# A change to a kernel

A Trainium2 kernel in raw Bass. Each change is traced through the code before it is run; then its result is given, and at the end why.

## The inputs

From the reference program:

~~~python
D_MODEL = 1024
BATCH = 1
SEQ = 256
DEPTH = 2
N_A_LAYERS = DEPTH // 2
N_B_LAYERS = DEPTH - N_A_LAYERS
LRU_WIDTH = D_MODEL
LRU_HEADS = 8
LRU_BLOCK = LRU_WIDTH // LRU_HEADS
CONV_WIDTH = 4
LRU_C = 8.0
ATTN_HEADS = 16
ATTN_HEAD_DIM = 64
ATTN_WIDTH = ATTN_HEADS * ATTN_HEAD_DIM
Q_BLOCK = 128
PEER_HEADS = 8
PEER_NKEYS = 128
PEER_EXPERTS = PEER_NKEYS * PEER_NKEYS
PEER_TOPK = 16
PEER_QDIM = 256
PEER_HALF = PEER_QDIM // 2
PEER_CHUNK = 128
PLE_DIM = 256
EPS = 1e-6
DEPTH_2 = 1
D_ATTN = D_MODEL // 2
HEAD_DIM_A = 64
N_HEADS_A = D_ATTN // HEAD_DIM_A
DILATED_PAIRS = ((128, 1), (512, 4), (2048, 16))
D_REC = D_MODEL - D_ATTN
HGRN_EXPAND = 128
N_HEADS_R = D_REC // HGRN_EXPAND
HEAD_DIM_R = D_REC // N_HEADS_R
HGRN_CHUNK = 32
D_FORGET = N_HEADS_R * HGRN_EXPAND
D_IN = 3 * D_ATTN + 2 * D_FORGET + 2 * D_REC
N_EXPERTS = 32
TOP_K = 4
D_FF = D_MODEL
SWIGLU_LIMIT = 7.0
SWIGLU_ALPHA = 1.702
MOE_BLOCK = 128
_drawn_inputs = setup_inputs
def setup_inputs(seed=0):
    out = dict(first_inputs(seed))
    for name, value in second_inputs(seed + 1).items():
        if name != "x":
            out[name + "_2"] = value
    return out
def setup_inputs(seed=0):
    import zlib
    import numpy as np
    out = dict(_drawn_inputs(seed))
    spreads = {}
    factors = {'a_b_r': 5.425,
     'a_b_i': 5.209,
     'norm_ffn': 2.799,
     'norm_ple': 4.641,
     'hgrn_lb_2': 3.028,
     'hgrn_norm_w_2': 2.674,
     'g_post_ffn_2': 3.97,
     'b_router_2': 2.669,
     'b_gu_2': 8.0,
     'b_down_2': 8.0}
    for name, (base, spread) in spreads.items():
        noise = np.random.default_rng([zlib.crc32(name.encode()), seed]).standard_normal(out[name].shape)
        drawn = base * np.exp(spread * noise) if base else spread * noise
        out[name] = __import__('jax').numpy.asarray(drawn.astype(out[name].dtype))
    for name, factor in factors.items():
        out[name] = (out[name] * factor).astype(out[name].dtype)
    return out
~~~

## The kernel

This version passes the check below. Parts that the changes do not touch are left out, as marked.

~~~python
from contextlib import ExitStack
import numpy as np
import concourse.bass as bass
from concourse import mybir
F32 = mybir.dt.float32
F32R = mybir.dt.float32r
U32 = mybir.dt.uint32
I32 = mybir.dt.int32
ALU = mybir.AluOpType
ACT = mybir.ActivationFunctionType
AX = mybir.AxisListType
P = 128
T = 256
TT = T // P
D = 1024
KC = D // P
EPS = 1e-6
HEADS = 16
PH = 8
NK = 128
TOPK = 16
E2 = 32
DIL_HEADS = 8
# ... lines 24 to 41 stand in the diff
CAP = 64
# ... lines 43 to 61 stand in the diff
        "ada0", "ada1", "ada2", "ada3", "ada4", "ada5")
V = {n: i for i, n in enumerate(VECS)}
C_MASK, C_TRI, C_ONES, C_NEG, C_CNT, C_REC, C_RESET = 0, 384, 512, 640, 1024, 1408, 1536
C_IOTA32, C_ECOL, C_END = 1792, 1824, 1832
def constant_tables():
# ... lines 67 to 72 left out
    def count(q0, k0):
# ... lines 74 to 82 left out
    iota = np.tile(np.arange(32, dtype=np.float32), (P, 1))
    small = np.concatenate([np.eye(P, dtype=np.float32), np.tile(np.arange(P, dtype=np.float32), (P, 1))], 1)
    ecol = np.tile(np.arange(P, dtype=np.float32)[:, None], (1, 8))
    late = np.concatenate([mask, tri, one, neg, cnt, rec, reset, iota, ecol], 1)
# ... lines 87 to 94 stand in the diff
    with ExitStack() as ctx:
        def sb(name, shape, dt=F32):
            return ctx.enter_context(nc.sbuf_tensor(name, shape, dt))
        def sem(name):
            return ctx.enter_context(nc.semaphore(name))
        ring = sb("ring", [P, RING, SLOT])
        big = sb("big", [P, 32768])
        def region(at, *shape):
            n = int(np.prod(shape))
            v = big[:, at:at + n]
            if len(shape) == 2:
                return v.rearrange("p (a b) -> p a b", a=shape[0])
            if len(shape) == 3:
                return v.rearrange("p (a b c) -> p a b c", a=shape[0], b=shape[1])
# ... lines 109 to 119 stand in the diff
        vecs = sb("vecs", [P, len(VECS), 8])
        ss = sb("ss", [P, 2])
# ... lines 122 to 135 stand in the diff
        ci = sb("ci", [P, TOPK], U32)
        cab = sb("cab", [P, 2, TOPK], U32)
        cabf = sb("cabf", [P, 2, TOPK])
        tiny = sb("tiny", [P, 16, 8])
        psum = ctx.enter_context(nc.psum_tensor("psum", [P, 8, 512], F32))
# ... lines 141 to 158 stand in the diff
        lru = [region(8448 + 2048 * i, KC, T) for i in range(6)]
        gate_sb = region(2048, TT, D)
        ple_t = region(4096, TT, D)
# ... lines 162 to 172 left out
        row = region(2048, D)
# ... lines 174 to 214 left out
        nth = region(11936, BLOCKS)
# ... lines 216 to 221 left out
        S = region(14144, TT, CAP)
# ... lines 223 to 234 left out
        rankT = region(20480, T)
        gT = region(20736, T)
# ... lines 237 to 247 stand in the diff
        x_loaded = sem("x_loaded")
        small_loaded = sem("small_loaded")
        var_ready, std_ready, hs_ready = sem("var_ready"), sem("std_ready"), sem("hs_ready")
        turned, xT_ready = sem("turned"), sem("xT_ready")
# ... lines 252 to 261 stand in the diff
        o_done, o_taken = sem("o_done"), sem("o_taken")
        cond_sig, cond_ready, diag_ready, row_done, row_taken = (
            sem("cond_sig"), sem("cond_ready"), sem("diag_ready"), sem("row_done"), sem("row_taken"))
        mod_turned = sem("mod_turned")
        silu_sig, silu_taken = sem("silu_sig"), sem("silu_taken")
        da_done, da_in, da_exp, da_p, da_turned, da_copied, da_o, da_taken = [sem(f"dil_{n}") for n in (
            "scores", "max", "exp", "probs", "turned", "copied", "out", "taken")]
        lb_in, lb_sig, f_ready, logf_ready, b_ready, eb_ready, kd_ready = [sem(f"rec_{n}") for n in (
            "lb_in", "lb_sig", "f", "logf", "b", "exp", "kd")]
        kdt_done, kdt_taken, am_done, am_taken, delta_done, state_ready, ro_done = [sem(f"rec_{n}") for n in (
            "kdt_done", "kdt_taken", "am_done", "am_taken", "delta_done", "state", "out")]
        moe_loaded, logits_done, gexp2_in, gexp2_out, g_ready, gT_done, gT_ready, bd_done, act_ready, sig_ready = [
            sem(f"moe_{n}") for n in ("loaded", "logits", "exp_in", "exp_out", "gates", "gates_turned", "gatesT",
                                      "bias_out", "act", "sigmoid")]
        w_loaded = [sem(f"moe_w{i}") for i in range(HALVES)]
# ... lines 277 to 280 left out
        gate_up_done, gate_taken, gather_done, x_taken, S_ready, SG_ready, E_ready = [sem(f"moe_{n}") for n in (
            "gate_up", "gate_taken", "gather_done", "x_taken", "onehot", "gates_onehot", "bias_onehot")]
        turn_done, actT_taken, actT_taken2, sgt_done, sgt_taken, out_taken, moe_done = [sem(f"moe_{n}") for n in (
            "act_turned", "act_taken", "act_taken2", "sg_turned", "sg_taken", "out_taken", "done")]
        member_ready, ranks_done = sem("moe_member"), sem("moe_ranks")
        y_ready, out_stored = sem("y_ready"), sem("out_stored")
        block = ctx.enter_context(nc.Block())
        @block.sync
        def _(sp):
            sp.dma_start(h[:], d["x"][0].rearrange("(a p) d -> p a d", p=P)).then_inc(x_loaded, 16)
            def half(n, f, src, words=SLOT):
                at = f * words // 2
                sp.dma_start(ring[:, n % RING, at:at + words // 2], src[:, at:at + words // 2]).then_inc(
                    loaded[2 * (n % RING) + f], 16)
# ... lines 295 to 322 stand in the diff
            load(FIRST["a_gates"], d["a_gates"], words=16 * P)
            plain("a_out", d["a_out"])
# ... lines 325 to 333 left out
            sp.wait_ge(tile_done, ENDS[FIRST["mix_out"]])
            for r in range(2):
                sp.dma_start(wring[r], w[0, r]).then_inc(w_loaded[r], 16)
            sp.wait_ge(tile_done, ENDS[FIRST["mix_out"] + 1])
# ... lines 338 to 341 left out
            with sp.Fori(0, n - 1) as i:
                sp.wait_ge(cell_ready, i + 1)
                sp.sem_inc(cell_seen, 1)
                e = sp.value_load(cell[0:1, 0:1], min_val=0, max_val=E2 - 1)
                sp.drain().then_inc(cell_taken, 1)
                for r in range(HALVES):
                    sp.wait_ge(w_free, i * HALVES + (r + 1))
                    sp.dma_start(wring[r], w[e, r]).then_inc(w_loaded[r], 16)
            sp.sem_inc(cell_taken, 2)
            sp.wait_ge(y_ready, TT)
            sp.dma_start(d["out"][0].rearrange("(a p) d -> p a d", p=P), hs).then_inc(out_stored, 16)
            sp.wait_ge(out_stored, 16)
        @block.tensor
        def _(pe):
            def slot_in(n, extra=0, halves=(0, 1)):
                for f in halves:
# ... lines 358 to 364 stand in the diff
                w = slot_in(n, extra).rearrange("p (k f) -> p k f", k=KC)
                m = ENDS[n] - 2
                for t in range(2):
# ... lines 368 to 373 left out
                    mm.then_inc(tile_done, 1)
            def tokens(stage, s, lhs, free=bank_free, extra=0, n=None):
# ... lines 376 to 378 left out
                for t in range(TT):
# ... lines 380 to 383 left out
                    mm.then_inc(tile_done, 1)
            def turn(i, src=hs):
                pe.wait_ge(hs_ready, 2 * (i + 1))
                for b in range(4):
                    for k in range(2):
                        for t in range(TT):
                            c = (2 * b + k) * P
# ... lines 391 to 403 stand in the diff
            for s in range(4):
                features("a_in", s, xT)
            w = slot_in(FIRST["a_gates"])
            m = tile0("a_gates")
            for g in range(8):
# ... lines 409 to 414 left out
                mm.then_inc(tile_done, 1)
# ... lines 416 to 418 left out
            def peer(l, i):
                turn(i)
                pe.wait_ge(xT_ready, 4 * (i + 1) + 4 * l)
# ... lines 422 to 425 left out
                pe.wait_ge(act_took, TILE_NTH[m - 1])
                for g in range(8):
                    bank_free(m + g)
                    for f in range(4):
                        j = 4 * (g % 4) + f
# ... lines 431 to 500 stand in the diff
                for s in range(2):
                    tokens(f"ple_gate{l}", s, xT)
# ... lines 503 to 505 left out
                for g in range(4):
# ... lines 507 to 510 left out
                    mm.then_inc(tile_done, 1)
# ... lines 512 to 514 left out
            pe.wait_ge(xT_ready, 20)
# ... lines 516 to 630 left out
            for c in range(7):
# ... lines 632 to 638 left out
                if c in (2, 6):
                    t = c // 4
                    pe.wait_ge(state_ready, 4 * (c + 1))
                    for a in range(REC_HEADS):
                        o = psum[:, 6 + t, a * P:(a + 1) * P]
                        pe.matmul(o, am[:, a, t, :], vr[:, t, a * P:(a + 1) * P], start=True, stop=False,
                                  skip_group_check=True)
# ... lines 646 to 760 left out
        def _(act):
            act.dma_start(small[:], d["small"]).then_inc(small_loaded, 16)
            act.dma_start(vecs[:], d["vecs"]).then_inc(small_loaded, 16)
            def tile_in(m, plus=0):
                act.wait_ge(tile_done, plus + (m + 1))
                return psum[:, m % 3, :]
            def root(i):
                act.wait_ge(var_ready, i + 1)
# ... lines 769 to 781 stand in the diff
            m = tile0("a_in")
            for g in range(4):
                act.activation(gy[:, 2 * g:2 * g + 2, :], two(tile_in(m + g)), ACT.Gelu_apprx_tanh).then_inc(act_took, 1)
            act.wait_ge(pads_ready, 1)
            for g in range(4, 8):
                act.activation(xb[:, 2 * g - 8:2 * g - 6, 3:3 + T], two(tile_in(m + g)), ACT.Copy).then_inc(act_took, 1)
            m = tile0("a_gates")
            for g in range(8):
                x = tile_in(m + g)
                for f in range(2):
                    j = 2 * g + f
                    i = act.activation(lru[j // 8][:, j % 8, :], x[:, f * T:(f + 1) * T], ACT.Sigmoid,
                                       bias=V8("b_r" if j < 8 else "b_i")[:, j % 8:j % 8 + 1])
                i.then_inc(act_took, 1)
# ... lines 796 to 802 left out
            def peer(l, i):
                root(i)
                m = tile0(f"peer_q{l}")
                for g in range(8):
                    act.activation(qT[:, 2 * g:2 * g + 2, :], two(tile_in(m + g)), ACT.Copy).then_inc(act_took, 1)
                m = tile0(f"peer_keys{l}")
# ... lines 809 to 868 stand in the diff
                m = tile0(f"ple_gate{l}")
                for g in range(4):
                    act.activation(gate_sb[:, g % 2, (g // 2) * 512:(g // 2 + 1) * 512], tile_in(m + g),
                                   ACT.Sigmoid).then_inc(act_took, 1)
# ... lines 873 to 876 left out
            for g in range(4):
                act.activation(kT[:, 2 * g:2 * g + 2, :], two(tile_in(m + g)), ACT.Copy).then_inc(act_took, 1)
            for g in range(4, 8):
                act.activation(v_sb[:, g % 2, (g - 4) // 2 * 512:(g - 4) // 2 * 512 + 512], tile_in(m + g),
                               ACT.Copy).then_inc(act_took, 1)
# ... lines 882 to 965 left out
        def _(dve):
            def tile_in(m, plus=0):
                dve.wait_ge(tile_done, plus + (m + 1))
                return psum[:, m % 3, :]
            def two(x):
                return x.rearrange("p (a b) -> p a b", a=2)
# ... lines 972 to 985 left out
            def gains(i, gain, gain2=None, shift=None):
                for b in range(4):
# ... lines 988 to 993 left out
                    if shift is None:
                        j.then_inc(xT_ready, 1)
                if gain2 is not None:
                    dve.drain().then_inc(xT_ready, 4)
                if shift is not None:
                    dve.drain()
# ... lines 1000 to 1012 stand in the diff
            dve.drain()
# ... lines 1014 to 1078 left out
            add_to_residual("a_out")
            def peer(l, i):
# ... lines 1081 to 1099 stand in the diff
                    yield 1
# ... lines 1101 to 1114 stand in the diff
                    dve.drain()
                    yield 1
# ... lines 1117 to 1127 stand in the diff
                    for half in range(2):
                        w = work if half else cand
                        dve.tensor_tensor(w, iota16.unsqueeze(1).to_broadcast([P, TOPK, TOPK]),
                                          cabf[:, half, :].unsqueeze(2).to_broadcast([P, TOPK, TOPK]), ALU.is_equal)
                    dve.drain()
                    yield 1
                    for half in range(2):
                        w = work if half else cand
                        dve.tensor_tensor(w, w, sif[:, half, :].unsqueeze(1).to_broadcast([P, TOPK, TOPK]),
                                          ALU.mult)
# ... lines 1138 to 1234 stand in the diff
                scaled()
                gains(i, V8(f"norm_ple{l}"))
                m = tile0(f"ple_proj{l}")
                dve.wait_ge(act_took, TILE_NTH[m - 1])
# ... lines 1239 to 1522 left out
            with dve.Fori(0, n) as i:
# ... lines 1524 to 1543 left out
                dve.tensor_copy(E, sel[:, bass.ds(i + 1, 1)].to_broadcast([P, CAP])).then_inc(E_ready, 1)
# ... lines 1545 to 1547 left out
                dve.tensor_copy(cell[0:1, :], experts_of[0:1, bass.ds(i + 2, 1)]).then_inc(cell_ready, 1)
# ... lines 1549 to 1552 left out
            spread(4, rf)
            scales(10, acc)
# ... lines 1555 to 1589 stand in the diff
            pool.dma_start(bgu[0:E2, :], d["bgu"]).then_inc(moe_loaded, 16)
            pool.dma_start(bdn[0:E2, :], d["bdn"]).then_inc(moe_loaded, 16)
# ... lines 1592 to 1599 left out
def kernel(**inputs):
# ... lines 1601 to 1611 left out
    out["a_gates"] = np.ascontiguousarray(
        np.concatenate([a["a_w_r"][0], a["a_w_i"][0]], 0).transpose(1, 0, 2)).reshape(P, 16 * P)
    out["a_out"] = _columns(a["a_w_out"][0])
# ... lines 1615 to 1624 stand in the diff
    out["pT"] = np.ascontiguousarray(a["p"].reshape(2, T, 2, P).transpose(0, 3, 2, 1))
    out["kv"] = _columns(a["w_kv"])
# ... lines 1627 to 1645 left out
~~~

## The check

Each version is built for the chip and then run in the instruction-level simulator with its race detector on. The run must end, and the outputs must be finite and agree with the reference within bounds. A version can fail by a data race, a semaphore race, a deadlock, NaN or inf, wrong values, a read of memory that it has not written, or a refusal by the build. The simulator fills memory that was never written with NaN and refuses most reads of bytes that still belong to an earlier tile.

## Change 1, to the kernel above

~~~diff
--- before.py
+++ after.py
@@ -24,18 +24,21 @@
 REC_HEADS = 4
 CHUNK = 32
 RING = 2
-UNIT = 512
-UNITS = 8
-PARTS = 3
 SLOT = 4096
+ROWS = 12
+ROW = 2 * D
+PAIRS = PH * TT
+PICKS = PAIRS * TOPK
+BATCH = 4
+DIAGS = 8
 NEG = -3.0e38
 SC = 0.125
 STREAM = (
     ("a_in", 4, "AA"), ("a_gates", 1, "A" * 8), ("a_out", 2, "DD"),
-    ("peer_q0", 4, "AA"), ("peer_keys0", 1, "A" * 8), ("peer_u0", 32, "AA"), ("peer_v0", 32, "--"),
+    ("peer_q0", 4, "AA"), ("peer_keys0", 1, "A" * 8),
     ("ple_gate0", 2, "AA"), ("ple_proj0", 1, "DDDD"),
     ("kv", 4, "AA"), ("bq", 2, "AA"), ("bo", 2, "DD"),
-    ("peer_q1", 4, "AA"), ("peer_keys1", 1, "A" * 8), ("peer_u1", 32, "AA"), ("peer_v1", 32, "--"),
+    ("peer_q1", 4, "AA"), ("peer_keys1", 1, "A" * 8),
     ("ple_gate1", 2, "AA"), ("ple_proj1", 1, "DDDD"),
     ("ada", 12, "D"), ("mix_in", 7, ("AA", "AA", "AA", "DD", "AA", "AA", "DD")), ("mix_out", 2, "DD"),
 )
@@ -43,19 +46,17 @@
 BLOCKS = E2 + T * 4 // CAP
 HALVES = 12
 def stream_plan():
-    first, ends, engine, nth, unit = {}, [], [], [], {}
-    count = {"A": 0, "D": 0, "-": 0}
+    first, ends, engine, nth = {}, [], [], []
+    count = {"A": 0, "D": 0}
     for stage, slots, who in STREAM:
         first[stage] = len(ends)
-        if stage.startswith(("peer_u", "peer_v")):
-            unit[stage] = UNITS * 32 * len(unit)
         for s in range(slots):
             for e in (who[s] if isinstance(who, tuple) else who):
                 count[e] += 1
                 engine.append(e)
                 nth.append(count[e])
             ends.append(len(engine))
-    return first, ends, engine, nth, unit
+    return first, ends, engine, nth
 VECS = ("norm_mix0", "norm_mix1", "kv_norm", "norm_ffn0", "norm_ffn1", "norm_ple0", "norm_ple1", "final_norm",
         "conv0", "conv1", "conv2", "conv3", "conv_b", "b_r", "b_i", "lam",
         "g_pre_mix", "g_post_mix", "g_pre_ffn", "g_post_ffn", "mix_norm", "c", "lb",
@@ -87,8 +88,7 @@
     assert late.shape[1] == C_END
     return small, late
 def build(nc, d):
-    FIRST, ENDS, TILE_ENGINE, TILE_NTH, FIRST_UNIT = stream_plan()
-    SPLIT = {FIRST[k] + s: FIRST_UNIT[k] + UNITS * s for k in FIRST_UNIT for s in range(32)}
+    FIRST, ENDS, TILE_ENGINE, TILE_NTH = stream_plan()
     def tile0(stage):
         s = FIRST[stage]
         return ENDS[s - 1] if s else 0
@@ -109,11 +109,6 @@
             return v
         h = sb("h", [P, TT, D])
         xT = region(20480, KC, T)
-        whi = sb("whi", [P, PARTS, UNIT], F32R)
-        wlo = sb("wlo", [P, PARTS, UNIT], F32R)
-        xhi = sb("xhi", [P, KC * T], F32R)
-        xlo = sb("xlo", [P, KC * T], F32R)
-        zero = sb("zero", [P, P])
         small = sb("small", [P, 2 * P])
         ident = small[:, 0:P]
         iota = small[:, P:2 * P]
@@ -122,14 +117,17 @@
         ms = sb("ms", [P, 2])
         std = sb("std", [P, 2])
         rstd = sb("rstd", [P, 2])
-        pick = sb("pick", [P, 3, TT, P])
         scratch = sb("scratch", [P, 3 * T])
-        pickT = scratch[:].rearrange("p (a b) -> p a b", a=3)
-        cval = sb("cval", [P, TT, PH, TOPK])
+        rows_of = sb("rows_of", [P, PICKS], U32)
+        gexp = sb("gexp", [P, PICKS])
+        gsum = sb("gsum", [P, PAIRS])
+        dots = sb("dots", [P, PICKS])
+        gelu = sb("gelu", [P, PICKS])
+        gated = sb("gated", [P, PICKS])
+        picked = sb("picked", [P, 2, TOPK])
         sv = sb("sv", [P, 2, TOPK])
         si = sb("si", [P, 2, TOPK], U32)
         sif = sb("sif", [P, 2, TOPK])
-        keys_in = scratch[:, 0:T].rearrange("p (a b) -> p a b", a=2)
         work = scratch[:, T:2 * T].rearrange("p (a b) -> p a b", a=TOPK)
         cand = scratch[:, 2 * T:3 * T].rearrange("p (a b) -> p a b", a=TOPK)
         cv = sb("cv", [P, TOPK])
@@ -141,18 +139,10 @@
         def V8(name):
             return vecs[:, V[name], :]
         hs = region(0, TT, D)
-        acts = region(0, NK, T)
+        uv = [region(ROW * r, ROW) for r in range(ROWS)]
+        gdiag = region(ROW * ROWS, DIAGS, P)
         scores = region(112 * T, TT, 16, NK)
         qT = region(96 * T, 16, T)
-        xh3, xl3 = (v[:].rearrange("p (k t) -> p k t", k=KC) for v in (xhi, xlo))
-        away, away2, hot1 = (v.rearrange("p (b k n) -> p b k n", b=2, k=4) for v in (
-            xhi[:, 0:1024], xhi[:, 1024:2048], xlo[:, 0:1024]))
-        def hot2(b, k):
-            n = 4 * b + k
-            if n < 6:
-                return pick[:, n // 2, n % 2, :]
-            return cval[:, n - 6].rearrange("p a b -> p (a b)")
-        vhi, vlo = (v[:].rearrange("p (b c) -> p b c", b=2) for v in (xhi, xlo))
         gy = region(2048, KC, T)
         xb = region(4096, KC, T + 3)
         xc = region(4096 + KC * (T + 3), KC, T)
@@ -237,11 +227,10 @@
         GB = region(20992, TT, BLOCKS)
         acc = region(22528, TT, D)
         loaded = [sem(f"half_loaded{i}") for i in range(2 * RING)]
-        hi_ready = sem("hi_ready")
-        lo_ready, pool_lo_ready = sem("lo_ready"), sem("pool_lo_ready")
-        part_room = sem("part_room")
-        xhi_ready, xlo_ready, vhi_ready, vlo_ready = sem("xhi_ready"), sem("xlo_ready"), sem("vhi_ready"), sem("vlo_ready")
-        away_ready, hot1_ready = sem("away_ready"), sem("hot1_ready")
+        uv_loaded = [sem(f"uv_loaded{r}") for r in range(ROWS)]
+        x_back, rows_ready, gexp_in, gexp_out = sem("x_back"), sem("rows_ready"), sem("gexp_in"), sem("gexp_out")
+        dots_ready, gelu_ready, gated_act = sem("dots_ready"), sem("gelu_ready"), sem("gated_act")
+        gdiag_ready, v_done = sem("gdiag_ready"), sem("v_done")
         tile_done = sem("tile_done")
         act_took = sem("act_took")
         dve_took = sem("dve_took")
@@ -252,10 +241,6 @@
         pads_ready, conv_ready, spl_ready = sem("pads_ready"), sem("conv_ready"), sem("spl_ready")
         expl_ready = sem("expl_ready")
         tanh_ready, sqrt_ready, gated_ready = sem("tanh_ready"), sem("sqrt_ready"), sem("gated_ready")
-        topk_done, gexp_in, gexp_out = sem("topk_done"), sem("gexp_in"), sem("gexp_out")
-        pick_ready, pick_turned, pickT_ready = sem("pick_ready"), sem("pick_turned"), sem("pickT_ready")
-        hot_ready, wmat_done, gated_acts = sem("hot_ready"), sem("wmat_done"), sem("gated_acts")
-        zero_ready = sem("zero_ready")
         p_loaded, late_loaded = sem("p_loaded"), sem("late_loaded")
         z_done, zabs_ready, zlog_ready, lm_ready = sem("z_done"), sem("zabs_ready"), sem("zlog_ready"), sem("lm_ready")
         suffix_done, aexp_in, aexp_out, a_ready = sem("suffix_done"), sem("aexp_in"), sem("aexp_out"), sem("a_ready")
@@ -295,28 +280,15 @@
             def load(n, src, words=SLOT):
                 b = n - RING
                 for f in range(2):
-                    if b in SPLIT:
-                        sp.wait_ge(part_room, SPLIT[b] + UNITS // 2 * (f + 1) + PARTS - 1)
-                    elif b >= 0 and f == 0:
+                    if b >= 0 and f == 0:
                         sp.wait_ge(tile_done, ENDS[b])
                     half(n, f, src, words)
             def plain(stage, w):
                 for s in range(w.shape[0]):
                     load(FIRST[stage] + s, w[s])
-            def experts(stage, w):
-                n0, u0 = FIRST[stage], FIRST_UNIT[stage]
-                for s in range(RING):
-                    load(n0 + s, w[s])
-                with sp.Fori(0, 5) as i:
-                    for s in range(6):
-                        for f in range(2):
-                            sp.wait_ge(part_room, i * 48 + (u0 + UNITS * s + UNITS // 2 * (f + 1) + PARTS - 1))
-                            half(n0 + s, f, w[i * 6 + (s + RING)])
             def peer(l):
                 plain(f"peer_q{l}", d["peer_wq"][l])
                 load(FIRST[f"peer_keys{l}"], d["keys"][l], words=16 * NK)
-                experts(f"peer_u{l}", d["peer_u"][l])
-                experts(f"peer_v{l}", d["peer_v"][l])
                 plain(f"ple_gate{l}", d["ple_gate"][l])
                 load(FIRST[f"ple_proj{l}"], d["ple_proj"][l], words=2 * D)
             plain("a_in", d["a_in"])
@@ -358,7 +330,7 @@
                     pe.wait_ge(loaded[2 * (n % RING) + f], extra + 16 * (n // RING + 1))
                 return ring[:, n % RING, :]
             def bank_free(m):
-                if m >= 3 and TILE_ENGINE[m - 3] != "-":
+                if m >= 3:
                     pe.wait_ge(act_took if TILE_ENGINE[m - 3] == "A" else dve_took, TILE_NTH[m - 3])
             def features(stage, s, rhs, free=bank_free, extra=0, n=None):
                 n = FIRST[stage] + s if n is None else n
@@ -391,13 +363,6 @@
                             mm = pe.transpose(psum[:, 4 + b, k * T + t * P:k * T + (t + 1) * P],
                                               src[:, t, c:c + P], ident)
                     mm.then_inc(turned, 1)
-            def unit(j, it=None):
-                if j % 3 == 2:
-                    pe.wait_ge(pool_lo_ready, (0 if it is None else it * 16) + (j + 1) // 3)
-                else:
-                    pe.wait_ge(lo_ready, (0 if it is None else it * 32) + (j + 1 - (j + 1) // 3))
-                return whi[:, j % PARTS, :], wlo[:, j % PARTS, :]
-            pe.sem_inc(part_room, 2)
             pe.wait_ge(small_loaded, 32)
             turn(0)
             pe.wait_ge(xT_ready, 4)
@@ -431,70 +396,20 @@
                         mm = pe.matmul(psum[:, (m + g) % 3, f * P:(f + 1) * P], qT[:, j, (g // 4) * P:(g // 4 + 1) * P],
                                        w[:, j * NK:(j + 1) * NK], start=True, stop=True)
                     mm.then_inc(tile_done, 1)
-                m0, u0 = tile0(f"peer_u{l}"), FIRST_UNIT[f"peer_u{l}"]
-                pe.wait_ge(xlo_ready, l + 1)
-                def u_slots(slots, it=None):
-                    for s in range(slots):
-                        for t in range(2):
-                            m = m0 + 2 * s + t
-                            pe.wait_ge(act_took, (0 if it is None else it * 12) + TILE_NTH[m - 3])
-                            for f in range(2):
-                                o = psum[:, m % 3, f * T:(f + 1) * T]
-                                for c in range(2):
-                                    j = u0 + UNITS * s + 4 * t + 2 * f + c
-                                    hi, lo = unit(j, it)
-                                    for k in range(4):
-                                        w = slice(k * P, (k + 1) * P)
-                                        mm = pe.matmul(o, hi[:, w], xh3[:, 4 * c + k, :], start=(c + k == 0), stop=False)
-                                        if k == 0:
-                                            mm.then_inc(part_room, 1)
-                                        pe.matmul(o, hi[:, w], xl3[:, 4 * c + k, :], start=False, stop=False)
-                                        mm = pe.matmul(o, lo[:, w], xh3[:, 4 * c + k, :], start=False,
-                                                       stop=(c == 1 and k == 3))
-                            mm.then_inc(tile_done, 1)
-                with pe.Fori(0, 5) as it:
-                    u_slots(6, it)
-                m0, u0 = m0 + 60, u0 + 240
-                u_slots(2)
-                pe.wait_ge(pick_ready, l + 1)
-                for r in range(3):
-                    for t in range(TT):
-                        c = (r % 2) * T + t * P
-                        mm = pe.transpose(psum[:, 4 + r // 2, c:c + P], pick[:, r, t, :], ident)
-                mm.then_inc(pick_turned, 1)
-                with pe.Fori(0, 16) as it:
-                    for g in range(4):
-                        pe.wait_ge(hot1_ready, it * 4 + (64 * l + g + 1))
-                        pe.wait_ge(hot_ready, it * 4 + (64 * l + g + 1))
-                        for k in range(4):
-                            o = psum[:, 4 + g, k * P:(k + 1) * P]
-                            mm = pe.matmul(o, hot1[:, g % 2, k, :].bitcast(F32), hot2(g % 2, k), start=True, stop=True)
-                        mm.then_inc(wmat_done, 1)
-                u0 = FIRST_UNIT[f"peer_v{l}"]
-                pe.wait_ge(vlo_ready, 32 * l + 1)
-                pe.wait_ge(zero_ready, 1)
-                for b in range(4):
-                    pe.matmul(psum[:, 4 + b, :], zero[:], h[:, 0, 0:512], start=True, stop=False, skip_group_check=True)
-                def v_slots(slots, s0, it=None, last=False):
-                    for s in range(slots):
-                        pe.wait_ge(vlo_ready, (0 if it is None else it * 6) + (32 * l + s0 + s + 1))
-                        for q in range(UNITS):
-                            e, c = q // 2, q % 2
-                            hi, lo = unit(u0 + UNITS * (s0 + s) + q, it)
-                            for t in range(TT):
-                                x = slice(e * T + t * P, e * T + (t + 1) * P)
-                                o = psum[:, 4 + 2 * t + c, :]
-                                end = last and s == slots - 1 and e == 3
-                                mm = pe.matmul(o, vhi[:, s % 2, x], hi, start=False, stop=False, skip_group_check=True)
-                                if t == 0:
-                                    mm.then_inc(part_room, 1)
-                                pe.matmul(o, vlo[:, s % 2, x], hi, start=False, stop=False, skip_group_check=True)
-                                mm = pe.matmul(o, vhi[:, s % 2, x], lo, start=False, stop=end, skip_group_check=True)
-                            if q % 4 == 3:
-                                mm.then_inc(tile_done, 1)
-                with pe.Fori(0, 5) as it:
-                    v_slots(6, 0, it)
-                v_slots(2, 30, last=True)
+                for t in range(TT):
+                    for k in range(KC):
+                        mm = pe.transpose(psum[:, 4 + 2 * t + k // 4, (k % 4) * P:(k % 4 + 1) * P],
+                                          xT[:, k, t * P:(t + 1) * P], ident)
+                mm.then_inc(x_back, 1)
+                pe.wait_ge(act_took, TILE_NTH[m + 7])
+                for n in range(PICKS):
+                    r, t, at = (PICKS * l + n) % ROWS, n // (PICKS // TT), n % (PICKS // TT)
+                    pe.wait_ge(gdiag_ready, PICKS * l + n + 1)
+                    for c in range(2):
+                        mm = pe.matmul(psum[:, 2 * t + c, :], gdiag[:, n % DIAGS, :],
+                                       uv[r][:, D + c * 512:D + (c + 1) * 512],
+                                       start=(at == 0), stop=(at == PICKS // TT - 1), skip_group_check=True)
+                    mm.then_inc(v_done, 1)
             def ple(l, i):
                 turn(i)
                 pe.wait_ge(xT_ready, 4 * (i + 1) + 4 * l)
@@ -769,13 +684,6 @@
                 act.activation(std[:], ms[:], ACT.Sqrt).then_inc(std_ready, 1)
             def two(x):
                 return x.rearrange("p (a b) -> p a b", a=2)
-            def high(j, n, f, it=None):
-                plus, extra = (0, 0) if it is None else (it * 48, it * 48)
-                if f % 4 == 0:
-                    act.wait_ge(loaded[2 * (n % RING) + f // 4], extra + 16 * (n // RING + 1))
-                act.wait_ge(part_room, plus + (j + 1))
-                act.activation(whi[:, j % PARTS, :], ring[:, n % RING, f * UNIT:(f + 1) * UNIT],
-                               ACT.Copy).then_inc(hi_ready, 1)
             act.wait_ge(spl_ready, 1)
             act.activation(tiny[:, 1, :], tiny[:, 0, :], ACT.Exp, scale=-1.0).then_inc(expl_ready, 1)
             root(0)
@@ -809,60 +717,28 @@
                 for g in range(8):
                     act.activation(scores[:, g // 4, 4 * (g % 4):4 * (g % 4) + 4, :],
                                    tile_in(m + g).rearrange("p (a b) -> p a b", a=4), ACT.Copy).then_inc(act_took, 1)
-                act.wait_ge(xT_ready, 4 * (i + 1) + 4 * l)
-                act.activation(xhi[:], xT.rearrange("p a b -> p (a b)"), ACT.Copy).then_inc(xhi_ready, 1)
-                m, n0, u0 = tile0(f"peer_u{l}"), FIRST[f"peer_u{l}"], FIRST_UNIT[f"peer_u{l}"]
-                flat = acts.rearrange("p a b -> p (a b)")
-                for j in range(PARTS):
-                    high(u0 + j, n0, j)
-                def u_slots(slots, s0, it=None):
-                    for s in range(s0, s0 + slots):
-                        for q in range(UNITS):
-                            j = UNITS * s + q + PARTS
-                            if j < 256 + PARTS - 1:
-                                high(u0 + j, n0 + j // UNITS, j % UNITS, it)
-                            if q % 4 == 3:
-                                g = 2 * s + q // 4
-                                at = g * 512 if it is None else it * (12 * 512) + g * 512
-                                x = tile_in(m + g, 0 if it is None else it * 12)
-                                act.activation(flat[:, bass.ds(at, 512)], x, ACT.Gelu_apprx_tanh).then_inc(act_took, 1)
-                with act.Fori(0, 4) as it:
-                    u_slots(6, 0, it)
-                act.wait_ge(topk_done, l + 1)
-                u_slots(8, 24)
-                act.wait_ge(gexp_in, l + 1)
-                act.activation(cval[:], cval[:], ACT.Exp).then_inc(gexp_out, 1)
-                def one_hot(b, n):
-                    act.wait_ge(away_ready, n)
-                    act.activation(away2[:, b], away[:, b].bitcast(F32), ACT.Square)
-                    act.drain()
-                    act.activation(hot1[:, b], away2[:, b].bitcast(F32), ACT.Relu, scale=-1.0, bias=iota[:, 1:2]).then_inc(hot1_ready, 1)
-                one_hot(0, 64 * l + 1)
-                one_hot(1, 64 * l + 2)
-                with act.Fori(0, 31) as it:
-                    for b in range(2):
-                        act.wait_ge(wmat_done, it * 2 + (64 * l + b + 1))
-                        one_hot(b, it * 2 + (64 * l + b + 3))
-                act.wait_ge(gated_acts, 64 * (l + 1))
-                n0, u0 = FIRST[f"peer_v{l}"], FIRST_UNIT[f"peer_v{l}"]
-                def stage(b, at):
-                    act.activation(vhi[:, b, :], flat[:, bass.ds(at, D)], ACT.Copy).then_inc(vhi_ready, 1)
-                def v_slots(slots, s0, it=None):
-                    for s in range(s0, s0 + slots):
-                        for q in range(UNITS):
-                            j = UNITS * s + q + PARTS
-                            if j < 256:
-                                high(u0 + j, n0 + j // UNITS, j % UNITS, it)
-                            if q == 1 and s < 31:
-                                stage((s + 1) % 2, (s + 1) * D if it is None else it * (6 * D) + (s + 1) * D)
-                stage(0, 0)
-                high(u0 + PARTS - 1, n0, PARTS - 1)
-                with act.Fori(0, 5) as it:
-                    v_slots(6, 0, it)
-                v_slots(2, 30)
+                def exponents(p):
+                    act.wait_ge(gexp_in, PAIRS * l + p + 1)
+                    x = gexp[:, p * TOPK:(p + 1) * TOPK]
+                    act.activation(x, x, ACT.Exp).then_inc(gexp_out, 1)
+                exponents(0)
+                exponents(1)
+                for p in range(PAIRS):
+                    for b in range(TOPK // BATCH):
+                        at, nth_batch = p * TOPK + b * BATCH, (PICKS * l + p * TOPK) // BATCH + b
+                        cols = slice(at, at + BATCH)
+                        act.wait_ge(dots_ready, nth_batch + 1)
+                        act.activation(gelu[:, cols], dots[:, cols], ACT.Gelu_apprx_tanh).then_inc(gelu_ready, 1)
+                        act.wait_ge(gated_act, nth_batch + 1)
+                        for n in range(at, at + BATCH):
+                            if n >= DIAGS:
+                                act.wait_ge(v_done, PICKS * l + n - DIAGS + 1)
+                            act.activation(gdiag[:, n % DIAGS, :], ident, ACT.Copy,
+                                           scale=gated[:, n:n + 1]).then_inc(gdiag_ready, 1)
+                    if p + 2 < PAIRS:
+                        exponents(p + 2)
             def ple(l, i):
-                act.wait_ge(vhi_ready, 32 * (l + 1))
-                act.wait_ge(vlo_ready, 32 * (l + 1))
+                act.wait_ge(v_done, PICKS * (l + 1))
                 act.dma_start(pT, d["pT"][l]).then_inc(p_loaded, 16)
                 act.dma_start(late, d["late"]).then_inc(late_loaded, 16)
                 root(i)
@@ -1000,13 +876,6 @@
                     for b in range(4):
                         o = xT[:, 2 * b:2 * b + 2, :]
                         dve.tensor_tensor(o, o, wide(shift[:, 2 * b:2 * b + 2], T), ALU.add).then_inc(xT_ready, 1)
-            def low(j, n, f, it=None):
-                if j % 3 == 2:
-                    return
-                dve.wait_ge(hi_ready, (0 if it is None else it * 48) + (j + 1))
-                dve.tensor_tensor(wlo[:, j % PARTS, :], ring[:, n % RING, f * UNIT:(f + 1) * UNIT],
-                                  whi[:, j % PARTS, :].bitcast(F32), ALU.subtract).then_inc(lo_ready, 1)
-            dve.memset(zero[:], 0.0).then_inc(zero_ready, 1)
             dve.wait_ge(small_loaded, 32)
             nl, t0, e1, s1, s2, pl = (tiny[:, i, :] for i in (2, 0, 1, 3, 4, 5))
             dve.tensor_scalar(nl, V8("lam"), -1.0, None, ALU.mult)
@@ -1081,19 +950,12 @@
                 scales(i, h)
                 scaled()
                 gains(i, V8(f"norm_ffn{l}"))
-                dve.wait_ge(xhi_ready, l + 1)
-                dve.tensor_tensor(xlo[:], xT.rearrange("p a b -> p (a b)"), xhi[:].bitcast(F32),
-                                  ALU.subtract).then_inc(xlo_ready, 1)
-                dve.wait_ge(act_took, TILE_NTH[tile0(f"peer_keys{l}") + 7])
                 sflat = scores.rearrange("p a b c -> p (a b c)")
-                cvflat = cval[:].rearrange("p a b c -> p (a b c)")
-                pflat = [pick[:, r].rearrange("p a b -> p (a b)") for r in range(3)]
                 iota16 = iota[:, 0:TOPK]
                 wflat, cflat = work.rearrange("p a b -> p (a b)"), cand.rearrange("p a b -> p (a b)")
                 def best16(vals, idx, src, spare):
                     dve.max(vals[:, 0:8], src)
                     dve.drain()
-                    yield 1
                     dve.max_index(idx[:, 0:8], vals[:, 0:8], src)
                     dve.match_replace(out=spare, in_to_replace=vals[:, 0:8], in_values=src, imm_value=NEG)
                     dve.drain()
@@ -1101,14 +963,13 @@
                     dve.max(vals[:, 8:16], spare)
                     dve.drain()
                     dve.max_index(idx[:, 8:16], vals[:, 8:16], spare)
-                def topk(at):
-                    dve.tensor_copy(keys_in.rearrange("p a b -> p (a b)"), sflat[:, bass.ds(at(256), 256)])
+                def topk(p):
+                    for half in range(2):
+                        at = (2 * p + half) * P
+                        yield from best16(sv[:, half, :], si[:, half, :], sflat[:, at:at + P],
+                                          wflat[:, half * P:(half + 1) * P])
+                        yield 1
                     dve.drain()
-                    yield 1
-                    for half in range(2):
-                        yield from best16(sv[:, half, :], si[:, half, :], keys_in[:, half, :], wflat[:, half * P:(half + 1) * P])
-                    dve.drain()
-                    yield 1
                     dve.tensor_copy(sif[:], si[:])
                     dve.tensor_tensor(cand, sv[:, 0, :].unsqueeze(2).to_broadcast([P, TOPK, TOPK]),
                                       sv[:, 1, :].unsqueeze(1).to_broadcast([P, TOPK, TOPK]), ALU.add)
@@ -1117,11 +978,11 @@
                     yield from best16(cv, ci, cflat, wflat)
                     dve.drain()
                     yield 1
-                    dve.tensor_copy(cvflat[:, bass.ds(at(TOPK), TOPK)], cv[:])
+                    dve.tensor_scalar(gexp[:, p * TOPK:(p + 1) * TOPK], cv[:], cv[:, 0:1], None,
+                                      ALU.subtract).then_inc(gexp_in, 1)
                     dve.tensor_single_scalar(cab[:, 0, :], ci[:], 4, ALU.logical_shift_right)
                     dve.tensor_single_scalar(cab[:, 1, :], ci[:], 15, ALU.bitwise_and)
                     dve.drain()
-                    yield 1
                     dve.tensor_copy(cabf[:], cab[:])
                     dve.drain()
                     yield 1
@@ -1138,97 +999,49 @@
                     dve.drain()
                     yield 1
                     for half in range(2):
-                        w = work if half else cand
-                        dve.tensor_reduce(pflat[half][:, bass.ds(at(TOPK), TOPK)], w, AX.X, ALU.add)
+                        dve.tensor_reduce(picked[:, half, :], work if half else cand, AX.X, ALU.add)
                     dve.drain()
+                    dve.scalar_tensor_tensor(rows_of[:, p * TOPK:(p + 1) * TOPK], picked[:, 0, :], float(NK),
+                                             picked[:, 1, :], ALU.mult, ALU.add).then_inc(rows_ready, 1)
                     yield 1
-                def topk_end():
-                    for t in range(TT):
-                        dve.tensor_tensor(pick[:, 2, t].rearrange("p (a b) -> p a b", a=PH), cval[:, t],
-                                          cval[:, t, :, 0:1].to_broadcast([P, PH, TOPK]), ALU.subtract)
+                for p in range(2):
+                    dve.wait_ge(act_took, TILE_NTH[tile0(f"peer_keys{l}") + p // 2])
+                    for _ in topk(p):
+                        pass
+                dve.wait_ge(act_took, TILE_NTH[tile0(f"peer_keys{l}") + 7])
+                dve.wait_ge(x_back, l + 1)
+                for p in range(PAIRS):
+                    steps = topk(p + 2) if p + 2 < PAIRS else iter(())
+                    t = p // PH
+                    x = psum[:, 4 + 2 * t:6 + 2 * t, :].rearrange("p a b -> p (a b)")
+                    total = gsum[:, p:p + 1]
+                    dve.wait_ge(gexp_out, PAIRS * l + p + 1)
+                    dve.tensor_reduce(total, gexp[:, p * TOPK:(p + 1) * TOPK], AX.X, ALU.add)
                     dve.drain()
-                    dve.tensor_copy(cval[:].rearrange("p a b c -> p (a b c)"), pflat[2]).then_inc(gexp_in, 1)
-                n0, u0 = FIRST[f"peer_u{l}"], FIRST_UNIT[f"peer_u{l}"]
-                for j in range(PARTS):
-                    low(u0 + j, n0, j)
-                with dve.Fori(0, 4) as it:
-                    for r in range(4):
-                        steps = topk(lambda n: it * (4 * n) + r * n)
-                        for q in range(12):
-                            j = 12 * r + q + PARTS
-                            low(u0 + j, n0 + j // UNITS, j % UNITS, it)
-                            for _ in range(2 if q < 11 else 99):
-                                if next(steps, 0) == 0:
-                                    break
-                dve.drain().then_inc(topk_done, 1)
-                for j in range(192 + PARTS, 256 + PARTS - 1):
-                    if j == 192 + 8:
-                        topk_end()
-                    low(u0 + j, n0 + j // UNITS, j % UNITS)
-                dve.wait_ge(gexp_out, l + 1)
-                sums = tiny[:, 7:9, :]
-                for t in range(TT):
-                    dve.tensor_reduce(sums[:, t, :], cval[:, t], AX.X, ALU.add)
-                dve.drain()
-                dve.reciprocal(sums, sums)
-                dve.drain()
-                for t in range(TT):
-                    dve.tensor_tensor(pick[:, 2, t].rearrange("p (a b) -> p a b", a=PH), cval[:, t],
-                                      sums[:, t, :].unsqueeze(2).to_broadcast([P, PH, TOPK]), ALU.mult)
-                dve.drain().then_inc(pick_ready, 1)
-                dve.wait_ge(pick_turned, l + 1)
-                dve.tensor_copy(pickT[:, 0:2, :], two(psum[:, 4, :]))
-                dve.tensor_copy(pickT[:, 2, :], psum[:, 5, 0:T])
-                dve.drain().then_inc(pickT_ready, 1)
-                dve.wait_ge(act_took, TILE_NTH[tile0(f"peer_v{l}") - 1])
-                dve.wait_ge(tile_done, tile0(f"peer_v{l}"))
-                kflat = scratch
-                def one_hot(g, at):
-                    for k in range(4):
-                        i = dve.tensor_scalar(hot2(g % 2, k), iota, kflat[:, bass.ds(at + (T + k), 1)],
-                                              kflat[:, bass.ds(at + (2 * T + k), 1)], ALU.is_equal, ALU.mult)
-                    i.then_inc(hot_ready, 1)
-                def gate(g, at, n):
-                    dve.wait_ge(wmat_done, n)
-                    x = acts[:, :, bass.ds(at, 4)]
-                    dve.tensor_tensor(x, x, psum[:, 4 + g % 4, :].rearrange("p (t i) -> p i t", t=4),
-                                      ALU.mult).then_inc(gated_acts, 1)
-                one_hot(0, 0)
-                with dve.Fori(0, 15) as it:
-                    for g in range(4):
-                        one_hot(g + 1, it * 16 + 4 * (g + 1))
-                        gate(g, it * 16 + 4 * g, it * 4 + (64 * l + g + 1))
-                for g in range(60, 64):
-                    if g < 63:
-                        one_hot(g + 1, 4 * (g + 1))
-                    gate(g, 4 * g, 64 * l + g + 1)
-                n0, u0 = FIRST[f"peer_v{l}"], FIRST_UNIT[f"peer_v{l}"]
-                aflat = acts.rearrange("p a b -> p (a b)")
-                def stage(s, at, plus=0):
-                    dve.wait_ge(vhi_ready, plus + (32 * l + s + 1))
-                    dve.tensor_tensor(vlo[:, s % 2, :], aflat[:, bass.ds(at, D)], vhi[:, s % 2, :].bitcast(F32),
-                                      ALU.subtract).then_inc(vlo_ready, 1)
-                def v_slots(slots, s0, it=None):
-                    for s in range(s0, s0 + slots):
-                        for q in range(UNITS):
-                            j = UNITS * s + q + PARTS
-                            if j < 256:
-                                low(u0 + j, n0 + j // UNITS, j % UNITS, it)
-                            if q == 3 and s < 31:
-                                if it is None:
-                                    stage(s + 1, (s + 1) * D)
-                                else:
-                                    stage(s + 1, it * (6 * D) + (s + 1) * D, it * 6)
-                stage(0, 0)
-                low(u0 + PARTS - 1, n0, PARTS - 1)
-                with dve.Fori(0, 5) as it:
-                    v_slots(6, 0, it)
-                v_slots(2, 30)
-                dve.wait_ge(tile_done, ENDS[FIRST[f"peer_v{l}"] + 31])
+                    dve.reciprocal(total, total)
+                    for s in range(TOPK):
+                        n = p * TOPK + s
+                        g = PICKS * l + n
+                        dve.wait_ge(uv_loaded[g % ROWS], 16 * (g // ROWS + 1))
+                        u = uv[g % ROWS][:, 0:D]
+                        j = dve.tensor_tensor_reduce(out=u, in0=x, in1=u, scale=1.0, scalar=0.0, op0=ALU.mult,
+                                                     op1=ALU.add, accum_out=dots[:, n:n + 1])
+                        if s % BATCH == BATCH - 1:
+                            j.then_inc(dots_ready, 1)
+                        next(steps, 0)
+                        if s == TOPK - 1:
+                            for _ in steps:
+                                pass
+                        if s % BATCH == BATCH - 1:
+                            cols = slice(n + 1 - BATCH, n + 1)
+                            dve.wait_ge(gelu_ready, g // BATCH + 1)
+                            dve.scalar_tensor_tensor(gated[:, cols], gelu[:, cols], total, gexp[:, cols],
+                                                     ALU.mult, ALU.mult).then_inc(gated_act, 1)
+                dve.wait_ge(v_done, PICKS * (l + 1))
                 for t in range(TT):
                     for c in range(2):
                         o = h[:, t, c * 512:(c + 1) * 512]
-                        dve.tensor_tensor(o, o, psum[:, 4 + 2 * t + c, :], ALU.add)
+                        dve.tensor_tensor(o, o, psum[:, 2 * t + c, :], ALU.add)
                 dve.drain()
             def ple(l, i):
                 scales(i, h)
@@ -1555,35 +1368,18 @@
             add_row_scaled(acc, hs)
         @block.gpsimd
         def _(pool):
-            def low(j, n, f, it=None):
-                if j % 3 != 2:
-                    return
-                pool.wait_ge(hi_ready, (0 if it is None else it * 48) + (j + 1))
-                pool.tensor_tensor(wlo[:, j % PARTS, :], ring[:, n % RING, f * UNIT:(f + 1) * UNIT],
-                                   whi[:, j % PARTS, :].bitcast(F32), ALU.subtract).then_inc(pool_lo_ready, 1)
-            def lows(stage, start, end):
-                n0, u0 = FIRST[stage], FIRST_UNIT[stage]
-                rounds = (end - start) // 48
-                with pool.Fori(0, rounds) as it:
-                    for j in range(start, start + 48):
-                        low(u0 + j, n0 + j // UNITS, j % UNITS, it)
-                for j in range(start + 48 * rounds, end):
-                    low(u0 + j, n0 + j // UNITS, j % UNITS)
             for l in range(2):
-                lows(f"peer_u{l}", 0, 256 + PARTS - 1)
-                pool.wait_ge(pickT_ready, l + 1)
-                pool.wait_ge(tile_done, tile0(f"peer_v{l}"))
-                def distances(b, at):
-                    pool.tensor_tensor(away[:, b], iota.unsqueeze(1).to_broadcast([P, 4, P]),
-                                       scratch[:, bass.ds(at, 4)].unsqueeze(2).to_broadcast([P, 4, P]),
-                                       ALU.subtract).then_inc(away_ready, 1)
-                distances(0, 0)
-                distances(1, 4)
-                with pool.Fori(0, 31) as it:
-                    for b in range(2):
-                        pool.wait_ge(hot1_ready, it * 2 + (64 * l + b + 1))
-                        distances(b, it * 8 + (4 * b + 8))
-                lows(f"peer_v{l}", PARTS - 1, 256)
+                table = d[f"peer_uv{l}"]
+                pool.wait_ge(x_back, l + 1)
+                for n in range(PICKS):
+                    g = PICKS * l + n
+                    if n % TOPK == 0:
+                        pool.wait_ge(rows_ready, g // TOPK + 1)
+                    if n >= ROWS:
+                        pool.wait_ge(v_done, g - ROWS + 1)
+                    pool.indirect_dma_start(uv[g % ROWS], None, table,
+                                            bass.IndirectOffsetOnAxis(rows_of[:, n:n + 1], 0)).then_inc(
+                                                uv_loaded[g % ROWS], 16)
             pool.wait_ge(hs_ready, 18)
             pool.memset(bgu, 0.0).then_inc(bgu_zero, 1)
             pool.wait_ge(bgu_zero, 1)
@@ -1615,10 +1411,8 @@
     out["peer_wq"] = np.stack([_columns(w) for w in a["peer_w_q"]])
     out["keys"] = np.ascontiguousarray(
         a["peer_sub_keys"].reshape(2, 16, NK, P).transpose(0, 3, 1, 2)).reshape(2, P, 16 * NK)
-    out["peer_u"] = np.ascontiguousarray(
-        a["peer_u"].reshape(2, P, 32, 4, KC, P).transpose(0, 2, 5, 3, 4, 1)).reshape(2, 32, P, SLOT)
-    out["peer_v"] = np.ascontiguousarray(
-        a["peer_v"].reshape(2, P, 32, SLOT).transpose(0, 2, 1, 3))
+    for l in range(2):
+        out[f"peer_uv{l}"] = np.concatenate([a["peer_u"][l], a["peer_v"][l]], 1)
     out["ple_gate"] = np.stack([_columns(w) for w in a["ple_w_gate"]])
     out["ple_proj"] = np.ascontiguousarray(
         a["ple_w_proj"].reshape(2, 2, P, D).transpose(0, 2, 1, 3)).reshape(2, P, 2 * D)
~~~

### Trace

1. The diff, in order.
- Constants: UNIT, UNITS and PARTS go. ROWS=12, ROW=2048, PAIRS=16, PICKS=256, BATCH=4 and DIAGS=8 come. STREAM loses peer_u and peer_v, and stream_plan loses "-" and unit.
- SBUF: whi, wlo, xhi, xlo, zero, pick and cval go. rows_of, gexp, gsum, dots, gelu, gated and picked come. In `big`, acts becomes uv[0..11] and gdiag.
- Semaphores: about 20 are replaced by 12 uv_loaded and nine others.
- SP: no expert loads and no part_room.
- PE: transposes of xT into banks 4-7 (x_back), then 256 gdiag matmul pairs into banks 0-3.
- ACT: exponents, gelu per batch, gdiag; `ple` waits for v_done.
- DVE: topk(p) unrolled as a generator, then dots, gated, and the residual from banks 0-3.
- Pool: 256 gathers per layer. Host: peer_uv{l} tables.

2. Plan and ring. Each layer loses 64 slots, an even number, and the slots, parities and tile thresholds after them are derived from FIRST, ENDS and TILE_NTH. In `load`, `if b >= 0 and f == 0` waits on ENDS[b]. ple_gate's first load waits for the slot two before it, the last peer_q slot, which holds. bank_free for ple_gate looks at key tiles, whose engine is A, so dropping the "-" test leaves no hole.

3. Space. whi and wlo freed 12288 bytes and xhi and xlo 16384; the five 256-word arrays cost 5120. SBUF use shrinks. Semaphores go from 20 removed to 21 added.

4. Layout of `big` in words. uv[r] is 2048r to 2048r+2048, ending at 24576. gdiag is 24576-25600. qT is 24576-28672. scores is 28672-32768. So uv[0] covers hs, uv[10] (20480-22528) is exactly xT, and gdiag lies on qT. Can a gather destroy xT while PE reads it? Pool does `pool.wait_ge(x_back, l + 1)`, and x_back is on the last of the 16 transposes, issued after peer_q and the keys matmuls. PE matmuls complete in program order by the Trainium skill's tensor engine page, so all reads of xT, hs and qT are over. Can ACT overwrite qT through gdiag early? ACT has taken all eight key tiles first, whose matmuls are the readers of qT. Scores stay untouched by both.

5. Banks 4-7. The DVE gains read the turned data there; PE waited for xT_ready 4*(i+1)+4*l before peer_q, so the x_back transposes overwrite data already taken. Element xT[:, k, t*P..] goes to bank 4+2t+k//4, columns (k%4)*128, so two banks flattened give [token, 1024] in feature order. DVE reads `psum[:, 4 + 2 * t:6 + 2 * t, :]` after `dve.wait_ge(x_back, l + 1)`. PE then writes only banks 0-3, so no shared bank.

6. Banks 0-3. Key tiles live in banks 0-2 and ACT reads them. PE does `pe.wait_ge(act_took, TILE_NTH[m + 7])` with m = tile0 of the keys before pick 0. For n=0, t=0, at=0: start in banks 0 and 1. n=127 stops. n=128: t=1, start in banks 2 and 3. Each bank holds one group, so no first_mm clears another sum. DVE adds `psum[:, 2 * t + c, :]` after v_done 256(l+1). The next PE writes to banks 0-2 follow turn(i), which waits hs_ready, issued by DVE after this addition and a drain.

7. Top-k, p=0 and 1. Key tile g fills scores[:, g//4, 4*(g%4)..], 512 columns, hence two pairs; the wait on tile p//2=0 covers both. Offset (2p+half)*128 for p=8 is 2048, the start of t=1, which matches t=p//PH. Inside the generator each result is drained before use: max then max_index, sif, cand, cab, cabf, picked. One yield was removed from best16, but its drain stays. rows_of = picked0*128 + picked1, at most 16383, exact in fp32. The old peer_u split experts as (P,32,4), with the first index on the output partition chosen by pick 0, so i*128+j is the row of the new table as well.

8. Gathers. Slot g%12, count 16*(g//12+1). g=0: uv[0], 16. g=12: waits v_done 1, count 32 on slot 0. l=1, g=256: slot 4, 256//12=21, target 352; earlier uses of slot 4 are g=4..244, which is 21 gathers, so 22*16=352 is right. For n<12 in layer 1 no v_done wait stands, yet x_back 2 comes after ple's and turn's dependencies on layer 0. One gather at a time uses each semaphore. rows_ready g//16+1 covers the index column.

9. Could a gather overwrite a row that DVE is still writing? The dot product writes `out=u` in place. PE's matmul on g needs gdiag_ready, which needs gated_act, then gelu_ready, then dots_ready on the batch's last product. The VectorE queue is strict FIFO, so the earlier three are complete as well. v_done therefore covers DVE's u write and PE's V read. PE's read of V itself inherits uv_loaded through the same chain. In-place writing touches only columns 0-1023.

10. Operands. tensor_tensor_reduce has one PSUM input and one SBUF input, so the one-PSUM-input rule holds; reading two banks in one instruction is allowed by the Trainium skill's page of advanced details. The ACT copy has a [P,1] scale, legal as a pointer operand. Whether the builder takes that with Copy is not printed; the engine itself does out = func(scale*in+bias). ident on ACT: DVE waited small_loaded, and gated_act passes that on. Gather destination [128,2048], one index per partition, on gpsimd, the engine meant for indirect DMA. No GpSimd operand is in PSUM.

11. Stale `total`? `dve.reciprocal(total, total)` has no drain after it. For p<14 the steps contain drains. For p=14 and 15 steps is empty. Then four products run, and gelu_ready depends on the fourth product's completion, after reciprocal in FIFO order. The scalar is read only after `dve.wait_ge(gelu_ready, ...)`. Ordered. The first reduce into total is drained before the reciprocal.

12. Deadlock trips. p=0: exponents(0) and (1) are satisfied by the prior topks. DVE at s=3 waits gelu 1; ACT needs only dots 1, then gated 1, four gdiags. At s=11 ACT needs v_done 1 for n=8, which PE gives from gdiag 1. Pool at n=12 needs v_done 1, available after the first batch, before DVE needs row 12. At s=15 the remaining steps of topk(2) run before the gelu wait, so gexp_in 3 and rows_ready 3 are posted; ACT's exponents(2) follows batch 4. DVE at p=2 waits gexp_out 3, after ACT finishes p=0. Last: p=13 makes topk(15), and ACT runs exponents(15) after p=13. Total v_done is 256 per layer. No cycle.

13. Values: gated = gelu*(1/sum)*exp, with exp of cv-cv[0]. gdiag is ident scaled by token, so its transpose times V gives each token its own row. Layer 1 rewrites gexp, dots, gelu and gated only after layer 0's readers have finished, by v_done. ACT's pT and late loads wait v_done 256(l+1), after DVE's last score and u accesses.

14. Removed names used in left-out lines (zero, acts, pick) cannot be checked; nothing printed uses them. The riskiest access is the gather into uv[10] over xT, closed by `pool.wait_ge(x_back, l + 1)`. The in-place dot buffer is closed by the v_done chain. The forecast is a pass, with some doubt left on builder rules for the indirect gather and the scaled Copy.

Verdict before the run: it passes the check (chance of passing: 83 in 100).

### Result

The version passed the check. It also gave the right result on a Trainium2 chip.

## Why change 1 passed

A near version failed with a data race:

~~~text
RaceCondition: Single-core race (core 0)
WRITE(big) without proper synchronization with prior op WRITE(big) which is DVE instruction #217, but this WRITE is only synchronized with DVE instructions through #215.
Prior Instruction I-6322 : DVE TENSOR_TENSOR_REDUCE wait:S[uv_loaded0]>=32 out=[dt.float32@big_set+24576:[[32768, 128], [1, 1024]], dt.float32@dots_set+12:[[256, 128], [1, 1]]] in=[dt.float32@psum_set+2048:[[4096, 128], [1, 1024]], dt.float32@big_set:[[32768, 128], [1, 1024]], 0, 1] isa_opcode=174 verify=True op_name=TENSOR_TENSOR_REDUCE rd1_en=True subdim=0 shape=CustomDveShape.TTSS imm2=0.0 row=1 perf_max=0 stateful=False 
[cut]
~~~

From that version to this one:

~~~diff
--- before.py
+++ after.py
@@ -141,6 +141,5 @@
         hs = region(0, TT, D)
         uv = [region(ROW * r, ROW) for r in range(ROWS)]
-        products = region(ROW * ROWS, 2, D)
-        gdiag = region(ROW * ROWS + 2 * D, DIAGS, P)
+        gdiag = region(ROW * ROWS, DIAGS, P)
         scores = region(112 * T, TT, 16, NK)
         qT = region(96 * T, 16, T)
@@ -1025,7 +1024,7 @@
                         g = PICKS * l + n
                         dve.wait_ge(uv_loaded[g % ROWS], 16 * (g // ROWS + 1))
-                        j = dve.tensor_tensor_reduce(out=products[:, n % 2, :], in0=x, in1=uv[g % ROWS][:, 0:D],
-                                                     scale=1.0, scalar=0.0, op0=ALU.mult, op1=ALU.add,
-                                                     accum_out=dots[:, n:n + 1])
+                        u = uv[g % ROWS][:, 0:D]
+                        j = dve.tensor_tensor_reduce(out=u, in0=x, in1=u, scale=1.0, scalar=0.0, op0=ALU.mult,
+                                                     op1=ALU.add, accum_out=dots[:, n:n + 1])
                         if s % BATCH == BATCH - 1:
                             j.then_inc(dots_ready, 1)
~~~

The easiest place to break is the full-width output that each `dve.tensor_tensor_reduce` must write, although only `accum_out` is used.

The near version wrote it to `products[:, n % 2, :]`. Its message names the product with `dots_set+12` and `big_set+24576`, so n=12 and half 0. The second write is not named; likely it is n=14, the next user of that half. In the printed generator the eleventh `yield 1` is reached at s=10 and the generator ends at s=11. No drain from `topk` then falls between s=12 and s=14, and `uv_loaded` does not cover the scratch. The rule, from the message, is that an unordered rewrite by the same engine is also a race.

Here `out=u` is the row's own first half, next written 12 picks later. The product's batch raises `dots_ready`; then follow `gelu_ready`, `gated_act`, `gdiag_ready` and `v_done`. Pool gathers only after `pool.wait_ge(v_done, g - ROWS + 1)`, and DVE waits on `uv_loaded[g % ROWS]` before it writes again. For the first twelve picks of layer 1, the wait on `x_back` stands in. The write leaves V intact, since PE reads from column D on.

The trace in hindsight. Step 9 decided it: it followed the chain from the batch's last product to `v_done` and saw that the in-place write spares V.

Step 12 is false in "At s=15 the remaining steps of topk(2) run": eleven yields are used by s=10, `rows_ready` 3 is posted there, and the generator ends at s=11. Its conclusion of no cycle stands.

Step 10's doubt about the scaled Copy and step 14's about the indirect gather are settled by the build and the run. Step 14's names in left-out lines are settled too. Step 6 rested on left-out lines for the order between the residual addition and `hs_ready`.

To carry over. When a reduction must also write a full output nobody reads, find the next write to those bytes and the wait or drain between the two, also on one engine and also for the trips where interleaved work has run out.
